# A change to a kernel

A Trainium2 kernel in Tile. Each change is traced through the code before it is run; then its result is given, and at the end why.

## The inputs

From the reference program:

~~~python
D_MODEL = 2048
BATCH = 1
SEQ = 256
DEPTH = 1
D_MIX = D_MODEL
W_ATTN = D_MIX // 4
W_CONV = D_MIX // 4
W_HGRN = D_MIX // 4
W_RET = D_MIX - W_ATTN - W_CONV - W_HGRN
HEAD_DIM = 64
N_ATTN_HEADS = W_ATTN // HEAD_DIM
N_KV_HEADS = 2
WINDOW = 128
ATTN_BLOCK = 128
CONV_WIDTH = 3
HGRN_HEADS = 4
HGRN_DK = W_HGRN // HGRN_HEADS
HGRN_DV = W_HGRN // HGRN_HEADS
HGRN_CHUNK = 64
RET_HEADS = 4
RET_DK = W_RET // RET_HEADS
RET_DV = W_RET // RET_HEADS
RET_CHUNK = 128
N_EXPERTS = 16
N_GROUPS = 4
EXPERTS_PER_GROUP = N_EXPERTS // N_GROUPS
TOP_K = 2
D_EXPERT = 1024
DEEPNORM_ALPHA = (2.0 * DEPTH) ** 0.25
DEEPNORM_BETA = (8.0 * DEPTH) ** -0.25
LN_EPS = 1e-5
HEAD_NORM_EPS = 1e-6
D_IN_PROJ = sum(SPLIT_SIZES)
SPLIT_POINTS = tuple(sum(SPLIT_SIZES[:i + 1]) for i in range(len(SPLIT_SIZES) - 1))
kernel_name = "hybrid_parallel_groups_deepnorm_grouped_moe"
_drawn_inputs = setup_inputs
def setup_inputs(seed: int = 0) -> dict:
    key = jax.random.key(seed)
    ks = jax.random.split(key, 21)
    f32 = jnp.float32
    def nrm(k, shape, scale):
        return jax.random.normal(k, shape, f32) * scale
    gamma0 = 1.0 - 2.0 ** (-5.0 - np.arange(RET_HEADS, dtype=np.float32))
    ret_logit0 = jnp.asarray(np.log(gamma0) - np.log1p(-gamma0), dtype=f32)
    return {
        "x": nrm(ks[0], (BATCH, SEQ, D_MODEL), 1.0),
        "emb_ln_g": 1.0 + nrm(ks[1], (D_MODEL,), 0.02),
        "emb_ln_b": nrm(ks[2], (D_MODEL,), 0.02),
        "w_in": nrm(ks[3], (DEPTH, D_MODEL, D_IN_PROJ), D_MODEL ** -0.5),
        "attn_sink": nrm(ks[4], (DEPTH, N_ATTN_HEADS), 0.5),
        "conv_w": nrm(ks[5], (DEPTH, CONV_WIDTH, W_CONV), CONV_WIDTH ** -0.5),
        "hgrn_lb": nrm(ks[6], (DEPTH, HGRN_HEADS * HGRN_DK), 1.0),
        "hgrn_norm_g": 1.0 + nrm(ks[7], (DEPTH, W_HGRN), 0.02),
        "ret_decay_logit": ret_logit0[None, None, :] + nrm(ks[8], (DEPTH, 2, RET_HEADS), 0.01),
        "ret_norm_g": 1.0 + nrm(ks[9], (DEPTH, W_RET), 0.02),
        "w_out": nrm(ks[10], (DEPTH, D_MIX, D_MODEL), D_MIX ** -0.5 * DEEPNORM_BETA),
        "ln1_g": 1.0 + nrm(ks[11], (DEPTH, D_MODEL), 0.02),
        "ln1_b": nrm(ks[12], (DEPTH, D_MODEL), 0.02),
        "router_w": nrm(ks[13], (D_MODEL, N_EXPERTS), D_MODEL ** -0.5),
        "router_b": nrm(ks[14], (N_EXPERTS,), 0.01),
        "w_gate": nrm(ks[15], (DEPTH, N_EXPERTS, D_MODEL, D_EXPERT), D_MODEL ** -0.5),
        "w_up": nrm(ks[16], (DEPTH, N_EXPERTS, D_MODEL, D_EXPERT), D_MODEL ** -0.5),
        "w_down": nrm(ks[17], (DEPTH, N_EXPERTS, D_EXPERT, D_MODEL), D_EXPERT ** -0.5 * DEEPNORM_BETA),
        "ln2_g": 1.0 + nrm(ks[18], (DEPTH, D_MODEL), 0.02),
        "ln2_b": nrm(ks[19], (DEPTH, D_MODEL), 0.02),
    }
def setup_inputs(seed=0):
    import zlib
    import numpy as np
    out = dict(_drawn_inputs(seed))
    spreads = {}
    factors = {'attn_sink': 92.786,
     'hgrn_norm_g': 23.752,
     'ret_norm_g': 30.106,
     'ln2_g': 22.852,
     'ln2_b': 23.417,
     'router_b': 4.002}
    for name, (base, spread) in spreads.items():
        noise = np.random.default_rng([zlib.crc32(name.encode()), seed]).standard_normal(out[name].shape)
        drawn = base * np.exp(spread * noise) if base else spread * noise
        out[name] = __import__('jax').numpy.asarray(drawn.astype(out[name].dtype))
    for name, factor in factors.items():
        out[name] = (out[name] * factor).astype(out[name].dtype)
    return out
~~~

## The kernel

This version passes the check below. Parts that the changes do not touch are left out, as marked.

~~~python
import math
from contextlib import ExitStack
import concourse.bass as bass
import concourse.tile as tile
from concourse import mybir
from concourse._compat import with_exitstack
from concourse.masks import make_identity
F32 = mybir.dt.float32
F32R = mybir.dt.float32r
BF16 = mybir.dt.bfloat16
I8 = mybir.dt.int8
AF = mybir.ActivationFunctionType
ALU = mybir.AluOpType
AX = mybir.AxisListType
PSUM = bass.MemoryType.PSUM
P = 128
S = 256
D = 2048
KD = D // P
NT = S // P
HEADS = 4
A_HEADS = 8
NE = 16
NG = 4
EG = 4
FE = 1024
CAP = 64
OVF_AT = 4
N_RING_0 = 3
N_RING_A = 11
N_RING_B = 2
N_RING = N_RING_0 + N_RING_A + N_RING_B
WINDOW = 128
LN_EPS = 1e-5
HN_EPS = 1e-6
ALPHA = 2.0 ** 0.25
_SPLIT = dict(a_q=512, a_k=128, a_v=128, c_b=512, c_c=512, c_h=512, g_q=512, g_zf=512, g_zb=512,
              g_i=512, g_o=512, r_q=512, r_k=512, r_v=512, r_g=512)
COL = {}
# ... lines 40 to 43 left out
Y_ATTN, Y_CONV, Y_HGRN, Y_RET = 0, 4, 8, 12
WARM = (12, 12, 3, 3, 22)
AHEAD = (3, 6, 9, 11, 14, 16, 19, 21, 24, 27, 29)
GATHER = {0: ((0, 2), (2, 2)), 2: ((4, 4),), 4: ((8, 4),), 6: ((12, 4),)}
def view(ap, offset, dims):
    return bass.AP(tensor=ap.tensor, offset=ap.offset + offset,
                   ap=[list(ap.ap[0])] + [list(d) for d in dims])
@with_exitstack
def encoder_kernel(ctx, tc, x, emb_ln_g, emb_ln_b, w_in, attn_sink, conv_w, hgrn_lb, hgrn_norm_g,
# ... lines 53 to 55 left out
    V, A, G, T = nc.vector, nc.scalar, nc.gpsimd, nc.tensor
    const = ctx.enter_context(tc.tile_pool(name="const", bufs=1, side="left"))
    stat = ctx.enter_context(tc.tile_pool(name="stat", bufs=4, side="left"))
    acc_pool = ctx.enter_context(tc.tile_pool(name="ps_acc", bufs=4, space=PSUM))
    mix_ps = ctx.enter_context(tc.tile_pool(name="ps_mix", bufs=4, space=PSUM))
    def bank(name):
        return mix_ps.tile([P, 512], F32, name=name, tag="mix")
    def abank(name):
        return acc_pool.tile([P, 512], F32, name=name, tag="acc")
    w_cm = tc.tile_pool(name="wstage", bufs=1, side="left")
    wp = w_cm.__enter__()
    y_cm = tc.tile_pool(name="ypool", bufs=1, side="left")
    yp = y_cm.__enter__()
    ring_0 = ctx.enter_context(tc.tile_pool(name="ring_0", bufs=1, side="right",
                                             reuse_waits="tile"))
    m_cm = tc.tile_pool(name="mixing", bufs=1, side="right")
# ... lines 72 to 79 left out
    def wtile(name):
        if n_ring[0] == N_RING and spare:
            return spare.pop(0)
        i = n_ring[0] % N_RING
        n_ring[0] += 1
        for pool, n in rings:
            if i < n:
                return pool.tile([P, 2048], F32, name=name, tag="w", bufs=n)
            i -= n
    def load_gate_up(e, k0, wi):
        wt = wtile(f"w{wi}_{e}_{k0}").rearrange("p (k f) -> p k f", k=2)
        nc.sync.dma_start(wt, (w_gate, w_up)[wi][0, e, k0 * P:(k0 + 2) * P, :]
                          .rearrange("(k p) f -> p k f", p=P))
        return wt
    def fetch(n):
        for _ in range(n):
            i = len(fetched)
            fetched.append(load_gate_up(0, i // 2 * 2, i % 2))
    x_sb = const.tile([P, NT, D], F32, name="x_sb")
# ... lines 99 to 102 left out
    ident = const.tile([P, P], F32, name="ident")
    make_identity(nc, ident)
    half = const.tile([P, 2 * HEADS], F32, name="half")
    G.memset(half[:], -0.5)
    rows_e = mp.tile([32, P], F32, name="rows_e")
    for i, src in enumerate((emb_ln_g, emb_ln_b)):
        A.dma_start(rows_e[16 * i:16 * i + 16, :], src.rearrange("(k p) -> k p", p=P))
    def wdma(src, k0, c0, n, name):
        raw = wp.tile([P, 2, 512], F32, name=f"raw_{name}", tag="raw", bufs=4)
        nc.sync.dma_start(raw[:, :, :n], src[k0 * P:(k0 + 2) * P, c0:c0 + n]
                          .rearrange("(k p) c -> p k c", p=P))
        return raw
    raws = [wdma(w_in[0], k0, COL["g_zf"], 512, f"g_zf{k0}") for k0 in range(0, 8, 2)]
    NROW = 16 * 4 + 12 + 4 * 3
    rows = const.tile([NROW, P], F32, name="rows")
# ... lines 118 to 123 left out
    dl_bc = const.tile([P, 8], F32, name="dl_bc")
    nc.sync.dma_start(dl_bc[:], ret_decay_logit.rearrange("o a h -> o (a h)").broadcast_to([P, 8]))
    sink_bc = const.tile([P, A_HEADS], F32, name="sink_bc")
    nc.sync.dma_start(sink_bc[:], attn_sink.broadcast_to([P, A_HEADS]))
    rb_bc = const.tile([P, NE], F32, name="rb_bc")
    nc.sync.dma_start(rb_bc[:], router_b.rearrange("(o e) -> o e", o=1).broadcast_to([P, NE]))
    rw_sb = const.tile([P, KD, NE], F32, name="rw_sb")
    nc.sync.dma_start(rw_sb[:], router_w.rearrange("(k p) e -> p k e", p=P))
    def blk(name):
        return mp.tile([P, 1024], F32, name=name, tag="blk", bufs=10)
    def rstd_of(dst, var, eps):
        n = var.shape[-1]
        G.tensor_scalar(dst, var, float(eps), None, op0=ALU.add)
        G.tensor_tensor(out=dst, in0=dst, in1=half[:, :n], op=ALU.pow)
    def affine(i, dst, src, scale, shift):
        if i % 2:
            A.activation(dst, src, AF.Identity, bias=shift, scale=scale)
        else:
            V.tensor_scalar(dst, src, scale, shift, op0=ALU.mult, op1=ALU.add)
    masks = const.tile([P, 7, P], I8, name="masks")
    slot = const.tile([P, CAP], F32, name="slot")
    tri = const.tile([P, P], BF16, name="tri")
    ones_bf = const.tile([P, P], BF16, name="ones_bf")
    ones = const.tile([P, P], F32, name="ones")
    lower = const.tile([P, 4, 4], I8, name="lower")
    cols = const.tile([P, NROW], F32, name="cols")
    lbs = const.tile([P, 4, 4], F32, name="lbs")
    lg = const.tile([P, 8], F32, name="lg")
    dabs = mp.tile([P, 384], F32, name="dabs")
    rpos = mp.tile([P, 384], F32, name="rpos")
    rneg = mp.tile([P, 384], F32, name="rneg")
    def col(base, k):
        return cols[:, base + k:base + k + 1]
    zmask = mp.tile([P, P], I8, name="zmask")
    def level_masks(levels):
        for i in levels:
            m = 1 << i
            mk = masks[:, i, :].rearrange("p (n m) -> p n m", m=m)
            G.affine_select(out=mk, in_=zmask.rearrange("p (n m) -> p n m", m=m),
                            pattern=[[-m, P // m], [0, m]], compare_op=ALU.is_ge, fill=1.0,
                            base=0, channel_multiplier=1)
            G.affine_select(out=mk, in_=mk, pattern=[[m, P // m], [0, m]], compare_op=ALU.is_ge,
                            fill=1.0, base=m - 1, channel_multiplier=-1)
    def router_masks():
        G.iota(slot[:], pattern=[[1, CAP]], base=1, channel_multiplier=0,
               allow_small_or_imprecise_dtypes=True)
        G.memset(ones_bf[:], 1.0)
        G.affine_select(out=tri[:], in_=ones_bf[:], pattern=[[1, P]], compare_op=ALU.is_gt, fill=0.0,
                        base=0, channel_multiplier=-1)
        G.memset(ones[:], 1.0)
        G.affine_select(out=lower[:], in_=zmask[:, :16].rearrange("p (a b) -> p a b", a=4),
                        pattern=[[-1, 4], [1, 4]], compare_op=ALU.is_ge,
                        fill=1.0, base=0, channel_multiplier=0)
    def distances():
        rel = mp.tile([P, 384], F32, name="rel", tag="dec", bufs=2)
        G.iota(rel[:], pattern=[[1, 384]], base=-P, channel_multiplier=-1,
               allow_small_or_imprecise_dtypes=True)
        far = mp.tile([P, 384], F32, name="far", tag="dec", bufs=2)
        G.tensor_scalar(rpos[:], rel[:], 0.0, None, op0=ALU.max)
        G.tensor_scalar(rneg[:], rel[:], -1.0, 0.0, op0=ALU.mult, op1=ALU.max)
        G.tensor_add(dabs[:], rpos[:], rneg[:])
        G.tensor_scalar(far[:], dabs[:], float(WINDOW), 1e30, op0=ALU.is_gt, op1=ALU.mult)
        G.tensor_add(dabs[:], dabs[:], far[:])
    def keep_warm(n):
        pw = bank("pw")
        for _ in range(n):
            T.matmul(pw[:, :P], ident[:], ident[:], start=True, stop=True)
    start = tc.manual_schedule(engines={mybir.EngineType.DVE, mybir.EngineType.Activation})
    start.__enter__()
    cols_e = mp.tile([P, 32], F32, name="cols_e")
    hT_hi = mp.tile([P, KD, S], F32R, name="hT_hi")
    hT_lo = mp.tile([P, KD, S], F32R, name="hT_lo")
    st_e = stat.tile([P, NT, 4, 6], F32, name="st_e", bufs=1)
    mv_e = stat.tile([P, NT, 2], F32, name="mv_e", bufs=1)
    rs_e = stat.tile([P, NT], F32, name="rs_e", bufs=1)
    nmr_e = stat.tile([P, 1], F32, name="nmr_e", bufs=1)
    h32 = {}
    def x_part(t, c):
        return x_sb[:, t, c * 512:(c + 1) * 512]
    def x_stats(t, cs):
        for c in cs:
            V.bn_stats(out=st_e[:, t, c, :], in_=x_part(t, c))
    def x_mean(t):
        V.bn_aggr(out=mv_e[:, t, :], in_=st_e[:, t].rearrange("p a b -> p (a b)"))
        rstd_of(rs_e[:, t:t + 1], mv_e[:, t, 1:2], LN_EPS)
    def x_norm(t, c):
        sl = x_part(t, c)
        if t == 0:
            A.activation(sl, sl, AF.Identity, bias=nmr_e[:], scale=rs_e[:, 0:1])
        else:
            V.tensor_scalar(sl, sl, mv_e[:, 1, 0:1], rs_e[:, 1:2], op0=ALU.subtract, op1=ALU.mult)
    def x_turn(t, c):
        pt = bank(f"pt_x{t}_{c}")
        for j in range(4):
            k = c * 4 + j
            T.transpose(pt[:, j * P:(j + 1) * P], x_sb[:, t, k * P:(k + 1) * P], ident[:])
        h32[t, c] = pt, blk(f"h32_{t}_{c}")[:, :512].rearrange("p (j t) -> p j t", j=4)
    def x_affine(t, c, js, i):
        pt, h = h32[t, c]
        for j in js:
            k = c * 4 + j
            affine(i, h[:, j, :], pt[:, j * P:(j + 1) * P], cols_e[:, k:k + 1],
                   cols_e[:, 16 + k:17 + k])
    def x_hi(t, c, j0=0, n=4):
        k0 = c * 4 + j0
        A.copy(hT_hi[:, k0:k0 + n, t * P:(t + 1) * P], h32[t, c][1][:, j0:j0 + n, :])
    def x_lo(t, c, j0=0, n=4):
        k0 = c * 4 + j0
        (V if t else G).tensor_tensor(out=hT_lo[:, k0:k0 + n, t * P:(t + 1) * P],
                                      in0=h32[t, c][1][:, j0:j0 + n, :],
                                      in1=hT_hi[:, k0:k0 + n, t * P:(t + 1) * P].bitcast(F32),
                                      op=ALU.subtract)
    def w_hi(raw, n, name):
        his = [wp.tile([P, 512], F32R, name=f"hi_{name}_{kk}", tag="hi", bufs=4) for kk in range(2)]
        for kk in range(2):
            A.copy(his[kk][:, :n], raw[:, kk, :n])
        return his
    def w_lo(raw, his, n, name, kks=(0, 1)):
        los = []
        for kk in kks:
            lo = wp.tile([P, 512], F32R, name=f"lo_{name}_{kk}", tag="lo", bufs=4)
            V.tensor_sub(lo[:, :n], raw[:, kk, :n], his[kk][:, :n].bitcast(F32))
            los.append(lo)
        return los
# ... lines 248 to 258 left out
    V.scalar_tensor_tensor(out=nmr_e[:], in0=mv_e[:, 0, 0:1], scalar=-1.0, in1=rs_e[:, 0:1],
                           op0=ALU.mult, op1=ALU.mult)
# ... lines 261 to 267 left out
        def w_split(i):
            raw = raws.pop(0) if raws else wdma(w_in[0], 2 * i, COL["g_zf"], 512, f"g_zf{2 * i}")
            hi = w_hi(raw, 512, f"g_zf{2 * i}")
            return hi, w_lo(raw, hi, 512, f"g_zf{2 * i}")
# ... lines 272 to 324 left out
    def constants():
# ... lines 326 to 336 left out
        lt = mp.tile([P, 3, 8], F32, name="lt")
        V.scalar_tensor_tensor(out=lt[:, 0, :], in0=dl_bc[:], scalar=-1.0, in1=dl_bc[:], op0=ALU.mult,
                               op1=ALU.min)
# ... lines 340 to 350 left out
        V.scalar_tensor_tensor(out=lg[:], in0=lt[:, 2, :], scalar=-2.0, in1=lg[:], op0=ALU.mult,
                               op1=ALU.add)
        yield
    tasks = [constants()]
    def pump():
        while tasks:
            try:
                next(tasks[0])
                return
            except StopIteration:
                tasks.pop(0)
    def drain():
        while tasks:
            pump()
    def wload(src, k0, c0, n, name):
        raw = wdma(src, k0, c0, n, name)
        hi = w_hi(raw, n, name)
        return hi, w_lo(raw, hi, n, name)
    def project(name, ft, tf, chunks=None):
        c0 = COL[name]
# ... lines 371 to 393 left out
    y_hi = yp.tile([P, KD, S], F32R, name="y_hi")
    y_lo = yp.tile([P, KD, S], F32R, name="y_lo")
    def split_y(f, src32, n):
        A.copy(y_hi[:, f:f + n, :], src32)
        V.tensor_sub(y_lo[:, f:f + n, :], src32, y_hi[:, f:f + n, :].bitcast(F32))
    def to_y(name, src, f0, gcol):
        y32 = blk(f"y32_{name}").rearrange("p (f s) -> p f s", f=4)
        for fp in range(2):
# ... lines 402 to 415 left out
    def to_tokens(name, acct):
        o = blk(name).rearrange("p (t f) -> p t f", t=NT)
        for t in range(NT):
            A.copy(o[:, t, :], acct[t][:])
        return o
    def silu_gate(name, acct):
        o = blk(f"s_{name}").rearrange("p (t f) -> p t f", t=NT)
        for t in range(NT):
            A.activation(o[:, t, :], acct[t][:], AF.Sigmoid)
            V.tensor_mul(o[:, t, :], o[:, t, :], acct[t][:])
        return o
    QQ = mp.tile([P, 2, HEADS, S], F32, name="QQ", tag="big", bufs=1)
    KK = ring_0.tile([P, 2, HEADS, S], F32, name="KK", tag="w", bufs=N_RING_0)
    TT = []
    for d, name in ((0, "g_zf"), (1, "g_zb")):
        accs, _ = project(name, 4, 0, None if d else first_chunks())
# ... lines 432 to 443 left out
    accs, _ = project("g_q", 4, 0)
# ... lines 445 to 447 left out
        sl = slice(2 * i, 2 * i + 2)
# ... lines 449 to 469 left out
            def part(arr, j, side):
                return view(arr[:, j, 0, :], side * m, [[2 * m, n2], [1, m]])
            def tot(arr, side, n):
                return view(arr[:, 0, :], side * m, [[2 * m, n2], [0, n]])
# ... lines 474 to 508 left out
    def hgrn_out(gi, sgo):
        yh = blk("yh").rearrange("p (t f) -> p t f", t=NT)
        for b in range(NT):
# ... lines 512 to 517 left out
            ms = stat.tile([P, HEADS], F32, name=f"ms_h{b}", tag="ms")
            sq = mp.tile([P, 512], F32, name=f"sq_h{b}", tag="tmp", bufs=2)
# ... lines 520 to 536 left out
    _, acct = project("g_i", 0, 512)
    fetch(1)
    gi = to_tokens("gi", acct)
    _, acct = project("g_o", 0, 512)
    sgo = silu_gate("g_o", acct)
    tasks.append(hgrn_out(gi, sgo))
    def attention(aq, ak, av):
        def scores(g, b):
            sc = blk(f"sc{b}{g}").rearrange("p (h s) -> p h s", h=4)
            ps = [bank(f"ps{b}{g}{j}") for j in range(2)]
            for hp in range(2):
                for j in range(2):
                    T.matmul(ps[j][:, hp * S:(hp + 1) * S],
                             aq[64 * j:64 * j + 64, g * 2 + hp, b * P:(b + 1) * P],
                             ak[64 * j:64 * j + 64, g, :], start=True, stop=True)
            for hp in range(2):
                for j in range(2):
                    h = g * 4 + hp * 2 + j
                    V.scalar_tensor_tensor(out=sc[:, hp * 2 + j, :],
                                           in0=dabs[:, (1 - b) * P:(1 - b) * P + S],
                                           scalar=-8.0 * 2.0 ** (-(h + 1)),
                                           in1=ps[j][:, hp * S:(hp + 1) * S], op0=ALU.mult,
                                           op1=ALU.add)
            mx = stat.tile([P, 4], F32, name=f"mx{b}{g}", tag="mx")
# ... lines 561 to 563 left out
            es = stat.tile([P, 4], F32, name=f"es{b}{g}", tag="es")
# ... lines 565 to 567 left out
            den = stat.tile([P, 4], F32, name=f"den{b}{g}", tag="den")
            for hh in range(4):
                A.activation(sc[:, hh, :], sc[:, hh, :], AF.Exp, bias=mx[:, hh:hh + 1],
                             scale=0.125, accum_out=den[:, hh:hh + 1])
            V.tensor_add(den[:], den[:], es[:])
            V.reciprocal(den[:], den[:])
# ... lines 574 to 576 left out
        def transposed(g, b, sc, pT):
            for hp in range(2):
                pp = bank(f"pp{b}{g}{hp}")
                for hh in range(2):
                    for sb in range(NT):
                        T.transpose(pp[:, (hh * 2 + sb) * P:(hh * 2 + sb + 1) * P],
                                    sc[:, hp * 2 + hh, sb * P:(sb + 1) * P], ident[:])
                V.tensor_copy(pT[hp][:, :, :, b, :], pp.rearrange("p (h s t) -> p h s t", h=2, s=NT))
        def weighted(g, pT):
            po = bank(f"pa{g}")
            for hp in range(2):
                for j in range(2):
                    for sb in range(NT):
                        T.matmul(po[64 * j:64 * j + 64, hp * S:(hp + 1) * S],
                                 av[:, sb, g * 64:(g + 1) * 64],
                                 pT[hp][:, j, sb].rearrange("p b t -> p (b t)"),
                                 start=(sb == 0), stop=(sb == NT - 1))
            split_y(Y_ATTN + 2 * g, po.rearrange("p (f s) -> p f s", f=2), 2)
        held = []
        for g in range(2):
            pT = [blk(f"pT{g}{hp}").rearrange("p (h s b t) -> p h s b t", h=2, s=NT, b=NT)
                  for hp in range(2)]
            for b in range(NT):
# ... lines 600 to 602 left out
                if held:
                    held.pop(0)()
                    yield
                held.append(lambda g=g, b=b, sc=sc, pT=pT: transposed(g, b, sc, pT))
            held.append(lambda g=g, pT=pT: weighted(g, pT))
        yield
        yield
# ... lines 610 to 612 left out
    accs, _ = project("a_q", 4, 0)
    aq = blk("aq").rearrange("p (f s) -> p f s", f=4)
    for i in range(2):
        A.copy(aq[:, 2 * i:2 * i + 2, :].rearrange("p f s -> p (f s)"), accs[i][:])
    accs, _ = project("a_k", 2, 0)
    akv = blk("akv")
    ak = akv[:, :512].rearrange("p (g s) -> p g s", g=2)
    av = akv[:, 512:768].rearrange("p (t f) -> p t f", t=NT)
    vT = akv[:, 768:1024]
    A.copy(vT, accs[0][:, S:2 * S])
    for g in range(2):
        for hf in range(2):
            A.copy(ak[64 * hf:64 * hf + 64, g, :], accs[0][64 * g:64 * g + 64, :S])
    def value_rows():
        pt = bank("pt_v")
        for t in range(NT):
            T.transpose(pt[:, t * P:(t + 1) * P], vT[:, t * P:(t + 1) * P], ident[:])
        A.copy(akv[:, 512:768], pt[:, :S])
        yield
    tasks.append(value_rows())
    tasks.append(attention(aq, ak, av))
    for c in range(4):
        for par, op in ((emb_ln_g, ALU.mult), (emb_ln_b, ALU.add)):
            bc = mp.tile([P, 512], F32, name=f"bc{c}{op}", tag="tmp", bufs=2)
# ... lines 637 to 641 left out
    def ret_scores(rq, rk, Aret):
        for h in range(HEADS):
            dec = mp.tile([P, 384], F32, name=f"dec{h}", tag="dec", bufs=2)
# ... lines 645 to 648 left out
            V.tensor_add(dec[:, P:2 * P], dec[:, P:2 * P], ident[:])
            pr = bank(f"pr{h}")
            for b in range(NT):
                T.matmul(pr[:, b * S:(b + 1) * S], rk[:, h, b * P:(b + 1) * P], rq[:, h, :],
# ... lines 653 to 657 left out
    def ret_out(Aret, rv, srg):
        yr = blk("yr").rearrange("p (t f) -> p t f", t=NT)
        for b in range(NT):
            po = bank(f"pr_o{b}")
            for h in range(HEADS):
                o = po[:, h * P:(h + 1) * P]
# ... lines 664 to 666 left out
            st = stat.tile([P, HEADS, 6], F32, name=f"st_r{b}", tag="st")
            mv = stat.tile([P, HEADS, 2], F32, name=f"mv_r{b}", tag="mvh")
            for h in range(HEADS):
                V.bn_stats(out=st[:, h, :], in_=po[:, h * P:(h + 1) * P])
                V.bn_aggr(out=mv[:, h, :], in_=st[:, h, :])
            rs = stat.tile([P, HEADS], F32, name=f"rs_r{b}", tag="ms")
# ... lines 673 to 685 left out
    accs, _ = project("r_q", 4, 0)
    rq = blk("rq").rearrange("p (h s) -> p h s", h=HEADS)
    for i in range(2):
        A.copy(rq[:, 2 * i:2 * i + 2, :].rearrange("p h s -> p (h s)"), accs[i][:])
    accs, _ = project("r_k", 4, 0)
    rk = blk("rk").rearrange("p (h s) -> p h s", h=HEADS)
    for i in range(2):
        A.mul(rk[:, 2 * i:2 * i + 2, :].rearrange("p h s -> p (h s)"), accs[i][:], float(P) ** -0.5)
    Aret = mp.tile([P, HEADS, NT, S], F32, name="Aret", tag="big", bufs=1)
    tasks.append(ret_scores(rq, rk, Aret))
    _, acct = project("r_v", 0, 512)
    rv = to_tokens("rv", acct)
    _, acct = project("r_g", 0, 512)
    srg = silu_gate("r_g", acct)
    tasks.append(ret_out(Aret, rv, srg))
    fetch(1)
    grw = const.tile([P, KD, 2, NE], F32, name="grw")
    rsum = const.tile([P, 2, NE], F32, name="rsum")
    def router_sums():
# ... lines 705 to 708 left out
        ksum = stat.tile([P, 2, NE], F32, name="ksum", tag="ksum", bufs=1)
        V.reduce_sum(ksum[:], grw.rearrange("p k i e -> p i e k"), axis=AX.X)
        yield
        pl = bank("prs")
        T.matmul(pl[:, :2 * NE], ones[:], ksum.rearrange("p i e -> p (i e)"), start=True, stop=True)
        V.tensor_copy(rsum[:, 0, :], pl[:, :NE])
        V.tensor_add(rsum[:, 1, :], pl[:, NE:2 * NE], rb_bc[:])
        yield
    tasks.append(router_sums())
    accs, _ = project("c_c", 4, 0)
    cc = blk("cc").rearrange("p (f s) -> p f s", f=4)
    for i in range(2):
        A.copy(cc[:, 2 * i:2 * i + 2, :].rearrange("p f s -> p (f s)"), accs[i][:])
    accs, _ = project("c_h", 4, 0)
    for i in range(2):
        sl = cc[:, 2 * i:2 * i + 2, :].rearrange("p f s -> p (f s)")
        V.tensor_mul(sl, sl, accs[i][:])
    cv = blk("cv").rearrange("p (f s) -> p f s", f=4)
    def convolution():
        for f in range(4):
            w = [col(R_CW, 4 * j + f) for j in range(3)]
            V.tensor_scalar(cv[:, f, 0:1], cc[:, f, 0:1], w[1], None, op0=ALU.mult)
            V.tensor_scalar(cv[:, f, 1:S], cc[:, f, 0:S - 1], w[0], None, op0=ALU.mult)
            V.scalar_tensor_tensor(out=cv[:, f, 1:S], in0=cc[:, f, 1:S], scalar=w[1],
                                   in1=cv[:, f, 1:S], op0=ALU.mult, op1=ALU.add)
            V.scalar_tensor_tensor(out=cv[:, f, 0:S - 1], in0=cc[:, f, 1:S], scalar=w[2],
                                   in1=cv[:, f, 0:S - 1], op0=ALU.mult, op1=ALU.add)
            yield
    tasks.append(convolution())
    accs, _ = project("c_b", 4, 0)
    drain()
    for i in range(2):
        sl = cv[:, 2 * i:2 * i + 2, :].rearrange("p f s -> p (f s)")
# ... lines 742 to 744 left out
    ring_a = ctx.enter_context(tc.tile_pool(name="ring_a", bufs=1, side="right",
                                             reuse_waits="tile"))
    rings.append((ring_a, N_RING_A))
    pre_cm = tc.tile_pool(name="pre", bufs=1, side="right")
    pre = pre_cm.__enter__()
    st1 = const.tile([P, NT, 4, 6], F32, name="st1")
    rlog = const.tile([P, NT, NE], F32, name="rlog")
    strips = const.tile([P, NE], F32, name="strips")
    V.reduce_sum(strips[:], ident.rearrange("p (j e) -> p e j", j=4)[:, :NE, :], axis=AX.X)
    logT = []
    def router_part(n):
        preT = pre.tile([P, NT, 512], F32, name=f"preT{n}", tag="preT")
        for t in range(NT):
            pt = bank(f"ppt{n}{t}")
            for j in range(4):
                T.transpose(pt[:, j * P:(j + 1) * P],
                            x_sb[:, t, n * 512 + j * P:n * 512 + (j + 1) * P], ident[:])
            A.copy(preT[:, t, :], pt[:])
        yield
        if n == 0:
            logT.append(bank("plogT"))
        for j in range(4):
            T.matmul(logT[0][32 * j:32 * j + 32, :S],
# ... lines 768 to 770 left out
    warm = const.tile([P, 1], F32, name="warm")
    A.activation(warm[:], y_hi[:, Y_CONV, 0:1].bitcast(F32), AF.Exp, scale=0.0)
    korder = [8, 10, 12, 14, 0, 2, 4, 6]
    for n in range(4):
        acct = [abank(f"wo{n}_{t}") for t in range(NT)]
        for k0 in korder:
            hi, lo = wload(w_out[0], k0, n * 512, 512, f"o{n}_{k0}")
# ... lines 778 to 793 left out
        for t in range(NT):
            V.bn_stats(out=st1[:, t, n, :], in_=x_sb[:, t, n * 512:(n + 1) * 512])
        tasks.append(router_part(n))
    drain()
    logS = pre.tile([P, NT, 512], F32, name="logS", tag="preT")[:, 0, :S]
    V.tensor_copy(logS, logT[0][:, :S])
    pl = bank("plog")
    for t in range(NT):
        T.matmul(pl[:, t * NE:(t + 1) * NE], logS[:, t * P:(t + 1) * P], strips[:], start=True,
# ... lines 803 to 807 left out
    ring_b = ctx.enter_context(tc.tile_pool(name="ring_b", bufs=1, side="left", reuse_waits="tile"))
    rings.append((ring_b, N_RING_B))
    mo = ctx.enter_context(tc.tile_pool(name="moe", bufs=2, side="left", reuse_waits="tile"))
    mv1 = const.tile([P, NT, 2], F32, name="mv1")
    for t in range(NT):
        V.bn_aggr(out=mv1[:, t, :], in_=st1[:, t].rearrange("p a b -> p (a b)"))
    rs1 = const.tile([P, NT], F32, name="rs1")
    rstd_of(rs1[:], mv1[:, :, 1], LN_EPS)
    nmr1 = const.tile([P, NT], F32, name="nmr1")
    V.scalar_tensor_tensor(out=nmr1[:], in0=mv1[:, :, 0], scalar=-1.0, in1=rs1[:], op0=ALU.mult,
                           op1=ALU.mult)
    def bc_last(ap2, n):
        return ap2.rearrange("p (a o) -> p a o", o=1).to_broadcast([P, ap2.shape[-1], n])
    rt = const.tile([P, 4, NT], F32, name="rt")
    for t in range(NT):
        V.scalar_tensor_tensor(out=rlog[:, t, :], in0=rsum[:, 0, :], scalar=mv1[:, t, 0:1],
                               in1=pl[:, t * NE:(t + 1) * NE], op0=ALU.mult, op1=ALU.subtract)
        V.scalar_tensor_tensor(out=rlog[:, t, :], in0=rlog[:, t, :], scalar=rs1[:, t:t + 1],
                               in1=rsum[:, 1, :], op0=ALU.mult, op1=ALU.subtract)
    V.tensor_reduce(out=rt[:, 0, :], in_=rlog[:], axis=AX.X, op=ALU.min)
    def rows_norm(c):
        for t in range(NT):
            sl = x_sb[:, t, c * 512:(c + 1) * 512]
            A.activation(sl, sl, AF.Identity, bias=nmr1[:, t:t + 1], scale=rs1[:, t:t + 1])
# ... lines 832 to 839 left out
    prob = const.tile([P, NT, NE], F32, name="prob")
    V.tensor_tensor(out=prob[:], in0=rlog[:], in1=bc_last(rt[:, 1, :], NE), op=ALU.mult)
    cmp2 = mo.tile([P, 512], F32, name="cmp2", tag="hh")
    cmp_a, cmp_b = [cmp2[:, 128 * i:128 * i + 128].rearrange("p (n a b) -> p n a b", a=4, b=4)
                    for i in range(2)]
    def ranks(dst, vals, n):
        other = view(vals, 0, [[4, n], [0, 4], [1, 4]])
        mine = view(vals, 0, [[4, n], [1, 4], [0, 4]])
        V.tensor_tensor(out=cmp_a[:, :n], in0=other, in1=mine, op=ALU.is_gt)
        V.tensor_tensor(out=cmp_b[:, :n], in0=other, in1=mine, op=ALU.is_ge)
        V.copy_predicated(cmp_a[:, :n], view(lower[:], 0, [[0, n], [4, 4], [1, 4]]), cmp_b[:, :n])
        V.reduce_sum(dst, cmp_a[:, :n], axis=AX.X)
    probg = prob.rearrange("p t (g e) -> p (t g) e", g=NG)
    rank = const.tile([P, 8, 4], F32, name="rank")
    ranks(rank[:], prob[:, 0, :], 8)
    comb = const.tile([P, 8, 4], F32, name="comb")
    V.scalar_tensor_tensor(out=comb[:], in0=rank[:], scalar=1.5, in1=probg, op0=ALU.is_lt,
                           op1=ALU.mult)
    V.tensor_scalar(rank[:], rank[:], 1.5, None, op0=ALU.is_lt)
    gsc = const.tile([P, 8], F32, name="gsc")
    V.reduce_sum(gsc[:], comb[:], axis=AX.X)
    grank = const.tile([P, 2, 4], F32, name="grank")
    ranks(grank[:], gsc[:], 2)
    sel = const.tile([P, 8, 4], BF16, name="sel")
    gr8 = bc_last(grank.rearrange("p t g -> p (t g)"), 4)
    V.scalar_tensor_tensor(out=sel[:], in0=gr8, scalar=0.5, in1=rank[:], op0=ALU.is_lt, op1=ALU.mult)
    sel_te = sel.rearrange("p (t g) e -> p t (g e)", t=NT)
    pp = bank("ppos")
    T.matmul(pp[:, :NE], tri[:], sel_te[:, 0, :], start=True, stop=True)
    T.matmul(pp[:, NE:2 * NE], ones_bf[:], sel_te[:, 0, :], start=True, stop=False)
# ... lines 870 to 872 left out
    V.scalar_tensor_tensor(out=rank[:], in0=gr8, scalar=0.5, in1=rank[:], op0=ALU.is_lt,
                           op1=ALU.mult)
    sel32 = rank.rearrange("p (t g) e -> p t (g e)", t=NT)
    posm = const.tile([P, NT, NE], F32, name="posm")
    V.scalar_tensor_tensor(out=posm[:], in0=pp[:, :2 * NE].rearrange("p (t e) -> p t e", t=NT),
                           scalar=1.0, in1=sel32, op0=ALU.add, op1=ALU.mult)
    def gather(pr):
        hot = mo.tile([P, NT, 2, CAP], F32, name=f"hot{pr}", tag="hot", bufs=3)
        V.tensor_tensor(out=hot[:], in0=view(slot[:], 0, [[0, NT], [0, 2], [1, CAP]]),
                        in1=view(posm[:, 0, :], 2 * pr, [[NE, NT], [1, 2], [0, CAP]]),
                        op=ALU.is_equal)
        xg = mo.tile([P, KD, P], F32, name=f"xg{pr}", tag="xg")
        def rows_of(k0, n=4):
            pt = bank(f"pg{pr}_{k0}")
            for j in range(n):
                k = k0 + j
                for t in range(NT):
                    T.matmul(pt[:, j * P:(j + 1) * P], x_sb[:, t, k * P:(k + 1) * P],
                             hot[:, t].rearrange("p e s -> p (e s)"), start=(t == 0),
                             stop=(t == NT - 1))
            for j in range(n):
                k = k0 + j
                affine(j, xg[:, k, :], pt[:, j * P:(j + 1) * P], col(R_1G, k), col(R_1B, k))
        return hot, xg, rows_of
    def gate_up(e, xg, before=None):
        ei = e % 2
        pgu = [abank(f"p{n}{e}") for n in ("g", "u")]
        for k0 in range(0, KD, 2):
            if before is not None:
                before(k0)
            for wi in range(2):
                i = k0 + wi
                wt = fetched[i] if e == 0 and i < len(fetched) else load_gate_up(e, k0, wi)
                for kk in range(2):
                    k = k0 + kk
                    for hf in range(2):
                        T.matmul(pgu[wi][64 * hf:64 * hf + 64, :], xg[:, k, ei * CAP:(ei + 1) * CAP],
                                 wt[:, kk, hf * 512:(hf + 1) * 512], start=(k == 0),
                                 stop=(k == KD - 1))
        return pgu
    hot, xg, rows_of = gather(0)
    accum = mo.tile([P, NT, D], F32, name="accum_w", tag="accum", bufs=1)
    spare += [mo.tile([P, D], F32, name="yy_w", tag="yy", bufs=1)[:],
              mo.tile([P, D], F32, name="xg_w", tag="xg")[:], accum[:, 0, :], accum[:, 1, :]]
# ... lines 917 to 922 left out
    V.tensor_tensor(out=comb_te, in0=comb_te, in1=bc_last(rt[:, 2, :], NE), op=ALU.mult)
    cmax = const.tile([P, 1], F32, name="cmax")
    V.reduce_max(cmax[:], pp[:, 2 * NE:3 * NE], axis=AX.X)
    cmax_i = const.tile([P, 1], mybir.dt.int32, name="cmax_i")
    V.tensor_copy(cmax_i[:], cmax[:])
    crest = const.tile([P, NT, NE], F32, name="crest")
    V.scalar_tensor_tensor(out=crest[:], in0=posm[:], scalar=CAP + 0.5, in1=comb_te, op0=ALU.is_gt,
                           op1=ALU.mult)
    def bcast_row(name, base, c):
        pb = bank(name)
        for j in range(4):
            r = base + c * 4 + j
            T.matmul(pb[:, j * P:(j + 1) * P], ident[:NROW, r:r + 1].to_broadcast([NROW, P]),
                     rows[:], start=True, stop=True)
        return pb
    def start_accum():
        for c in range(4):
            sl = slice(c * 512, (c + 1) * 512)
            pb = bcast_row(f"b1g{c}", R_1G, c)
            for t in range(NT):
                V.scalar_tensor_tensor(out=accum[:, t, sl], in0=x_sb[:, t, sl], scalar=ALPHA,
                                       in1=pb[:], op0=ALU.mult, op1=ALU.mult)
            pb = bcast_row(f"b1b{c}", R_1B, c)
            for t in range(NT):
                V.scalar_tensor_tensor(out=accum[:, t, sl], in0=pb[:], scalar=ALPHA,
                                       in1=accum[:, t, sl], op0=ALU.mult, op1=ALU.add)
    eid = const.tile([P, NE], F32, name="eid")
    G.iota(eid[:], pattern=[[1, NE]], base=0, channel_multiplier=0,
           allow_small_or_imprecise_dtypes=True)
    def overflow(t, ht):
        for c in range(4):
            pt = bank(f"opt{t}{c}")
            for j in range(4):
                k = c * 4 + j
# ... lines 957 to 960 left out
        cur = const.tile([P, 1], F32, name=f"ocur{t}")
        V.memset(cur[:], 0.0)
        with tc.For_i(0, NE, 1) as e:
            oh = mo.tile([P, NE], F32, name=f"ooh{t}", tag="ct")
            ce = mo.tile([P, 1], F32, name=f"oce{t}", tag="ct")
# ... lines 966 to 969 left out
            hid = mo.tile([P, 8, P], F32, name=f"ohid{t}", tag="yy", bufs=1)
            def ow(src, name):
                wt = mo.tile([P, 512], F32, name=name, tag="hh")
                nc.sync.dma_start(wt.rearrange("p (o f) -> p o f", o=1),
                                  src.rearrange("o p f -> p o f"))
                return wt
            for fh in range(2):
                pgu = [abank(f"op{n}{t}{fh}") for n in ("g", "u")]
                for k in range(KD):
                    for wi, w in ((0, w_gate), (1, w_up)):
                        wt = ow(w[0, bass.ds(e, 1), k * P:(k + 1) * P, fh * 512:(fh + 1) * 512],
                                f"ow{t}{wi}_{fh}_{k}")
                        for f in range(4):
                            T.matmul(pgu[wi][:, f * P:(f + 1) * P], wt[:, f * P:(f + 1) * P],
                                     ht[:, k, :], start=(k == 0 and f == 0), stop=(k == KD - 1),
                                     skip_group_check=True)
                hv = hid[:, fh * 4:fh * 4 + 4, :].rearrange("p f s -> p (f s)")
# ... lines 987 to 989 left out
            for c in range(4):
                po = bank(f"opo{t}{c}")
                for f in range(8):
                    wt = ow(w_down[0, bass.ds(e, 1), f * P:(f + 1) * P, c * 512:(c + 1) * 512],
                            f"owd{t}{c}{f}")
                    T.matmul(po[:], hid[:, f, :], wt[:], start=(f == 0), stop=(f == 7))
                sl = accum[:, t, c * 512:(c + 1) * 512]
                V.scalar_tensor_tensor(out=sl, in0=po[:], scalar=ce[:, 0:1], in1=sl, op0=ALU.mult,
                                       op1=ALU.add)
    def hidden(e, pgu):
        hh = mo.tile([P, 512], F32, name=f"hh{e}", tag="hh")
        A.activation(hh[:], pgu[0][:], AF.Sigmoid)
        V.tensor_mul(hh[:], hh[:], pgu[0][:])
        V.tensor_mul(hh[:], hh[:], pgu[1][:])
        pt = bank(f"pht{e}")
        for j in range(4):
            T.transpose(pt[:, j * P:(j + 1) * P], hh[:, j * P:(j + 1) * P], ident[:])
        hT = mo.tile([P, 4, P], F32, name=f"hT{e}", tag="hT", bufs=1)
        A.copy(hT.rearrange("p j s -> p (j s)"), pt[:])
        return hT
    def down(e, hT, yy):
        p0 = 64 * (e % 2)
        pd = [abank(f"pd{b}{e}") for b in range(2)]
        for fc in range(8):
            wt = wtile(f"wd_{e}_{fc}")
            nc.sync.dma_start(wt[:], w_down[0, e, fc * P:(fc + 1) * P, :])
            hf, j = fc // 4, fc % 4
            for b in range(2):
                for dh in range(2):
                    T.matmul(pd[b][64 * dh:64 * dh + 64, :], hT[:, j, 64 * hf:64 * hf + 64],
                             wt[:, (2 * b + dh) * 512:(2 * b + dh + 1) * 512], start=(fc == 0),
                             stop=(fc == 7))
        for b in range(2):
            for dh in range(2):
                dst = yy[p0:p0 + 64, (2 * b + dh) * 512:(2 * b + dh + 1) * 512]
                (A.copy if dh else V.tensor_copy)(dst, pd[b][64 * dh:64 * dh + 64, :])
    def weights_of(pr, hot, dup=None):
        hc = mo.tile([P, NT, 2, CAP], F32, name=f"hc{pr}{dup}", tag="hot", bufs=3)
        for i in range(2):
            e = i if dup is None else dup
            V.tensor_tensor(out=hc[:, :, i, :], in0=hot[:, :, e, :],
                            in1=view(comb[:, 0, :], 2 * pr + e, [[NE, NT], [0, CAP]]), op=ALU.mult)
        pt = bank(f"pct{pr}{dup}")
        for t in range(NT):
            T.transpose(pt[:, t * P:(t + 1) * P], hc[:, t].rearrange("p e s -> p (e s)"), ident[:])
        ct = mo.tile([P, S], F32, name=f"ct{pr}{dup}", tag="ct")
        V.tensor_copy(ct[:], pt[:, :S])
        return ct
    def scatter(name, ct, yy, n):
        for c in range(4):
            for t in range(NT):
                ps = bank(f"psc{name}_{t}{c}")
                T.matmul(ps[:], ct[:n, t * P:(t + 1) * P], yy[:n, c * 512:(c + 1) * 512], start=True,
                         stop=True)
                sl = accum[:, t, c * 512:(c + 1) * 512]
                V.tensor_add(sl, sl, ps[:])
    NP = NE // 2
    pending = None
    for pr in range(NP):
        if pr == OVF_AT:
# ... lines 1050 to 1052 left out
            with tc.If(n_max > CAP):
                ht = mo.tile([P, KD, P], F32, name="ohT", tag="xg")
# ... lines 1055 to 1057 left out
        if pr > 0:
            pgu = gate_up(2 * pr, xg)
        ct = weights_of(pr, hot, 0 if lastp else None)
        hT = hidden(2 * pr, pgu)
        if pending is not None:
            scatter(*pending)
        yy = mo.tile([P, D], F32, name=f"yy{pr}", tag="yy", bufs=1)
        down(2 * pr, hT, yy)
        if pr == 0:
            accum = mo.tile([P, NT, D], F32, name="accum", tag="accum", bufs=1)
            start_accum()
        if lastp:
            g2b2 = []
            def before(k0):
                if k0 == 4:
                    scatter("l0", ct, yy, 64)
                elif k0 in (8, 12):
                    gb = wtile(f"ln2_{k0}")
                    for i in range(4):
                        pb = bcast_row(f"b2{k0}{i}", R_2G if k0 == 8 else R_2B, i)
                        A.copy(gb[:, i * 512:(i + 1) * 512], pb[:])
                    g2b2.append(gb)
            pgu = gate_up(2 * pr + 1, xg, before)
            ct = weights_of(pr, hot, 1)
        else:
            pgu = gate_up(2 * pr + 1, xg)
            hot_n, xg_n, rows_of = gather(pr + 1)
            for k0 in range(0, KD, 4):
                rows_of(k0)
        hT = hidden(2 * pr + 1, pgu)
        if not lastp:
            down(2 * pr + 1, hT, yy)
            pending = (f"{pr}", ct, yy, P)
            hot, xg = hot_n, xg_n
    e = NE - 1
    st2 = const.tile([P, NT, 4, 6], F32, name="st2")
    wl = []
    for c in range(4):
        for q in range(2):
            wt = wtile(f"wl_{c}{q}").rearrange("p (k f) -> p k f", k=4)
            nc.sync.dma_start(wt, w_down[0, e, q * 512:(q + 1) * 512, c * 512:(c + 1) * 512]
                              .rearrange("(k p) f -> p k f", p=P))
            wl.append(wt)
    def last_scatter(c, pd):
        yl = mo.tile([P, 512], F32, name=f"yl{c}", tag="hh")[:, :S]
        A.copy(yl, pd[:, :S])
        for dh in range(2):
            ps = bank(f"psl{c}{dh}")
            for t in range(NT):
                T.matmul(ps[:, t * S:(t + 1) * S], ct[64 * dh:64 * dh + 64, t * P:(t + 1) * P],
                         yl[64 * dh:64 * dh + 64, :], start=True, stop=True)
            sl = accum[:, :, c * 512 + dh * S:c * 512 + (dh + 1) * S]
            V.tensor_add(sl, sl, ps.rearrange("p (t f) -> p t f", t=NT))
        for t in range(NT):
            V.bn_stats(out=st2[:, t, c, :], in_=accum[:, t, c * 512:(c + 1) * 512])
    pds = [abank(f"pdl{c}") for c in range(4)]
    with tc.manual_schedule(engines={mybir.EngineType.PE}):
        for i in range(8):
            c, q = i // 2, i % 2
            for j in range(4):
                for dh in range(2):
                    T.matmul(pds[c][64 * dh:64 * dh + 64, :S], hT[:, j, 64 * q:64 * q + 64],
                             wl[i][:, j, dh * S:(dh + 1) * S], start=(q == 0 and j == 0),
                             stop=(q == 1 and j == 3))
            if q == 0 and c > 0:
                last_scatter(c - 1, pds[c - 1])
        last_scatter(3, pds[3])
    mv2 = const.tile([P, NT, 2], F32, name="mv2")
    for t in range(NT):
        V.bn_aggr(out=mv2[:, t, :], in_=st2[:, t].rearrange("p a b -> p (a b)"))
    rs2 = const.tile([P, NT], F32, name="rs2")
    rstd_of(rs2[:], mv2[:, :, 1], LN_EPS)
    nmr2 = const.tile([P, NT], F32, name="nmr2")
    V.scalar_tensor_tensor(out=nmr2[:], in0=mv2[:, :, 0], scalar=-1.0, in1=rs2[:], op0=ALU.mult,
                           op1=ALU.mult)
    for c, t in ((0, 0), (0, 1), (1, 0), (1, 1), (2, 0), (3, 0), (3, 1), (2, 1)):
        if True:
            cs = slice(c * 512, (c + 1) * 512)
            sl = accum[:, t, cs]
            if 2 * c + t < 5:
                A.activation(sl, sl, AF.Identity, bias=nmr2[:, t:t + 1], scale=rs2[:, t:t + 1])
                V.tensor_mul(sl, sl, g2b2[0][:, cs])
                G.tensor_add(sl, sl, g2b2[1][:, cs])
            else:
                V.scalar_tensor_tensor(out=sl, in0=sl, scalar=mv2[:, t, 0:1], in1=g2b2[0][:, cs],
                                       op0=ALU.subtract, op1=ALU.mult)
                V.scalar_tensor_tensor(out=sl, in0=sl, scalar=rs2[:, t:t + 1], in1=g2b2[1][:, cs],
                                       op0=ALU.mult, op1=ALU.add)
            (nc.sync if t else A).dma_start(out[0, t * P:(t + 1) * P, cs], sl)
_INS = ['x', 'emb_ln_g', 'emb_ln_b', 'w_in', 'attn_sink', 'conv_w', 'hgrn_lb', 'hgrn_norm_g',
        'ret_decay_logit', 'ret_norm_g', 'w_out', 'ln1_g', 'ln1_b', 'router_w', 'router_b',
        'w_gate', 'w_up', 'w_down', 'ln2_g', 'ln2_b']
def kernel(**inputs):
    import numpy as np
    import concourse.bacc as bacc
    from concourse.bass_utils import run_bass_kernel_spmd
    nc = bacc.Bacc("TRN2", target_bir_lowering=False, num_devices=1)
    arrays, args = {}, []
    for name in _INS:
        a = np.ascontiguousarray(inputs[name])
        arrays[f"in_{name}"] = a
        args.append(nc.dram_tensor(f"in_{name}", a.shape, mybir.dt.from_np(a.dtype),
                                   kind="ExternalInput").ap())
    args.append(nc.dram_tensor("out_0", (1, S, D), F32, kind="ExternalOutput").ap())
# ... lines 1162 to 1166 left out
~~~

## The check

Each version is built for the chip and then run in the instruction-level simulator with its race detector on. The run must end, and the outputs must be finite and agree with the reference within bounds. A version can fail by a data race, a semaphore race, a deadlock, NaN or inf, wrong values, a read of memory that it has not written, or a refusal by the build. The simulator fills memory that was never written with NaN and refuses most reads of bytes that still belong to an earlier tile. Tile gives a tile its slot at its first write; tiles of one tag take their slots in the order in which the code first writes them, while other ready work may be reordered; a deadlock over slots is found when the kernel is built.

## Change 1, to the kernel above

~~~diff
--- before.py
+++ after.py
@@ -1090,38 +1090,49 @@
             pending = (f"{pr}", ct, yy, P)
             hot, xg = hot_n, xg_n
     e = NE - 1
-    st2 = const.tile([P, NT, 4, 6], F32, name="st2")
+    st2 = const.tile([P, NT, 8, 6], F32, name="st2")
+    blocks = [(0, 512), (512, 512), (1024, 512), (1536, 256), (1792, 256)]
     wl = []
-    for c in range(4):
+    for c0, w in blocks:
         for q in range(2):
-            wt = wtile(f"wl_{c}{q}").rearrange("p (k f) -> p k f", k=4)
-            nc.sync.dma_start(wt, w_down[0, e, q * 512:(q + 1) * 512, c * 512:(c + 1) * 512]
+            wt = wtile(f"wl_{c0}{q}")[:, :4 * w].rearrange("p (k f) -> p k f", k=4)
+            nc.sync.dma_start(wt, w_down[0, e, q * 512:(q + 1) * 512, c0:c0 + w]
                               .rearrange("(k p) f -> p k f", p=P))
             wl.append(wt)
-    def last_scatter(c, pd):
-        yl = mo.tile([P, 512], F32, name=f"yl{c}", tag="hh")[:, :S]
-        A.copy(yl, pd[:, :S])
+    def last_scatter(c0, w, pd):
+        hw = w // 2
+        yl = mo.tile([P, 512], F32, name=f"yl{c0}", tag="hh")[:, :hw]
+        A.copy(yl, pd[:, :hw])
         for dh in range(2):
-            ps = bank(f"psl{c}{dh}")
+            if dh == 0 or w == 512:
+                ps = bank(f"psl{c0}{dh}")
+                f0 = 0
             for t in range(NT):
-                T.matmul(ps[:, t * S:(t + 1) * S], ct[64 * dh:64 * dh + 64, t * P:(t + 1) * P],
+                T.matmul(ps[:, t * S + f0:t * S + f0 + hw],
+                         ct[64 * dh:64 * dh + 64, t * P:(t + 1) * P],
                          yl[64 * dh:64 * dh + 64, :], start=True, stop=True)
-            sl = accum[:, :, c * 512 + dh * S:c * 512 + (dh + 1) * S]
-            V.tensor_add(sl, sl, ps.rearrange("p (t f) -> p t f", t=NT))
-        for t in range(NT):
-            V.bn_stats(out=st2[:, t, c, :], in_=accum[:, t, c * 512:(c + 1) * 512])
-    pds = [abank(f"pdl{c}") for c in range(4)]
+            f0 += hw
+            if f0 == S:
+                sl = accum[:, :, c0 + (dh + 1) * hw - S:c0 + (dh + 1) * hw]
+                V.tensor_add(sl, sl, ps.rearrange("p (t f) -> p t f", t=NT))
+        for i in range(c0 // S, (c0 + w) // S):
+            for t in range(NT):
+                V.bn_stats(out=st2[:, t, i, :], in_=accum[:, t, i * S:(i + 1) * S])
+    pds = [abank(f"pdl{c0}") for c0, _ in blocks[:4]]
+    pds.append(pds[3])
     with tc.manual_schedule(engines={mybir.EngineType.PE}):
-        for i in range(8):
-            c, q = i // 2, i % 2
+        for i in range(2 * len(blocks)):
+            b, q = i // 2, i % 2
+            hw = blocks[b][1] // 2
+            p0 = P if b == 4 else 0
             for j in range(4):
                 for dh in range(2):
-                    T.matmul(pds[c][64 * dh:64 * dh + 64, :S], hT[:, j, 64 * q:64 * q + 64],
-                             wl[i][:, j, dh * S:(dh + 1) * S], start=(q == 0 and j == 0),
-                             stop=(q == 1 and j == 3))
-            if q == 0 and c > 0:
-                last_scatter(c - 1, pds[c - 1])
-        last_scatter(3, pds[3])
+                    T.matmul(pds[b][64 * dh:64 * dh + 64, p0:p0 + hw],
+                             hT[:, j, 64 * q:64 * q + 64], wl[i][:, j, dh * hw:(dh + 1) * hw],
+                             start=(q == 0 and j == 0), stop=(q == 1 and j == 3))
+            if q == 0 and b > 0:
+                last_scatter(*blocks[b - 1], pds[b - 1])
+        last_scatter(*blocks[4], pds[4][:, P:])
     mv2 = const.tile([P, NT, 2], F32, name="mv2")
     for t in range(NT):
         V.bn_aggr(out=mv2[:, t, :], in_=st2[:, t].rearrange("p a b -> p (a b)"))
~~~

### Trace

1. The hunk, part by part.
- `st2` grows from `[P, NT, 4, 6]` to `[P, NT, 8, 6]`.
- `blocks` splits the last 512 columns into two of 256. Tag "w" gets ten loads instead of eight, and the last four use `[:, :1024]`.
- `last_scatter(c0, w, pd)`: `hw` is 256 or 128. For `w == 256` one "mix" bank `ps` takes both `dh` halves, followed by one `tensor_add`. `bn_stats` runs on 256-column pieces.
- `pds[4]` is `pds[3]`, written at column offset `P`.
- The manual PE loop runs ten trips instead of eight.

2. Loads. For (1536, 256), `wt` is `[:, :1024]` viewed as `[128, 4, 256]`. The source `w_down[0, 15, q*512:(q+1)*512, 1536:1792]` rearranges to `[128, 4, 256]`, so the shapes agree. For (1792, 256) the columns end at 2048, inside D. The matmul reads `wl[i][:, j, dh*128:(dh+1)*128]`, inside the loaded 256 columns.

Can ten tiles starve the ring? `N_RING` is 3 + 11 + 2 = 16, and `wtile` advances one index per call. The two `g2b2` tiles must live to the end. After `ln2_8` (taken at `k0 == 8`) the calls are:
- four gate/up loads (k0 = 8, 10);
- `ln2_12`;
- four loads (k0 = 12, 14);
- the ten `wl` tiles.

The `wl` tiles are therefore calls 10 to 19 after `ln2_8`. The old eight were calls 10 to 17, which already passes distance 16, so a fixed index-to-slot mapping cannot be what happens. Slots come from each tag's free pool, so a held tile only shrinks its pool by one. The worst case is `ring_b` with 2 slots, which cannot hold both `g2b2` tiles, because they are five calls apart and `ring_b` covers two neighbouring indices. Every pool keeps a slot that turns over as PE consumes `wl` in order. The starting value of `n_ring` depends on omitted lines.

3. The shared accumulator bank, trips i = 6 to 9.
- i = 6 (b = 3, q = 0): `start` at j = 0 writes columns 0:128, with dh = 0 on partitions 0:64 and dh = 1 on 64:128.
- i = 7 (q = 1): accumulates and ends with `stop` at j = 3.
- i = 8 (b = 4, q = 0, `p0` = 128): `start` again in the same bank, on columns 128:256.

Does that spoil block 3? The Trainium skill, "PSUM — Partial Sum Buffer", states that a first matmul clears the written-bits of its bank and quadrants but not the data. Block 3's group closed at i = 7, so nothing accumulates onto it later. Next, `last_scatter(1536, 256, pds[3])` runs `A.copy(yl, pd[:, :128])` in the middle of block 4's group. ScalarE writes and reads do not change the bits, and i = 9 adds onto columns 128:256, whose bits i = 8 set. The copy and the matmuls run on two engines within one tile, so Tile orders them by bank: the copy follows i = 8, and i = 9 follows the copy. The copy needs a "hh" slot. It takes the slot of `yl512`, whose readers were issued after i = 4, so no cycle forms.

4. Row tiles among the `pds` writes. The stationary operand `hT[:, j, 64*q:64*q+64]` spans all 128 partitions, so it has a single row position. The two `dh` outputs are column tiles on disjoint partitions. These writes are safe in one bank.

5. Indices in `last_scatter` for w = 512, c0 = 0. Each `dh` takes a fresh bank with `f0 = 0`. The writes cover `t*256 : t*256+256`, then `f0` becomes 256 = S. `sl` is columns 0:256 for dh = 0 and 256:512 for dh = 1, as in the old code.

6. Indices for w = 256, c0 = 1536, hw = 128.
- dh = 0: new bank `psl15360`, columns 0:128 (t = 0) and 256:384 (t = 1). `f0` becomes 128, so there is no add.
- dh = 1: the same `ps`, columns 128:256 and 384:512. `f0` becomes 256.
- `sl` = 1536 + 256 − 256 = 1536 up to 1792.

All 512 columns are written before the add reads them. In `pd`, partitions 0:64 hold columns c0:c0+128 and partitions 64:128 hold c0+128:c0+256, which matches the placement by `f0`. For c0 = 1792, `pds[4][:, P:][:, :128]` is columns 128:256 and `sl` is 1792:2048. Each matmul has its own `start` and `stop`, so no sum is lost to cleared bits.

7. Neighbours on PE for w = 256. The four matmuls are issued back to back:
- The dh = 0 pair reads `ct[0:64, ...]` and `yl[0:64, :]`: K = 64, row position 0.
- The dh = 1 pair reads `ct[64:128, ...]` and `yl[64:128, :]`: row position 64.

The Trainium skill, "TensorE: Matmul & The Clock Gate", states that the row position follows the operands' start partition and that matmuls in different row groups run concurrently. It also states that they start and end in program order, which still allows overlap. Both pairs output M = 128, so they write all four quadrants of the one bank `psl15360`.

Does anything separate (dh = 0, t = 1) from (dh = 1, t = 0)? The `bank()` call is skipped by `if dh == 0 or w == 512`. The `tensor_add` is skipped by `if f0 == S`, so no VectorE access lies between them. Both depend on the same `A.copy`. Tile gives two TensorE instructions queue order only, and `manual_schedule` fixes the order without adding a completion wait.

The Trainium skill, "PSUM — Partial Sum Buffer", states that different row tiles must not access one bank at the same time and that software must synchronise them. It reports a collision error at four or more fp32 columns per matmul, and disjoint columns do not avoid it. These matmuls write 128 columns each. The old code gave each `dh` its own `bank(f"psl{c}{dh}")`, and `scores` likewise uses `ps[j]` per row half. The change removes that separation, leaving an unordered bank conflict.

8. Statistics. The ranges of `i` are 0–1, 2–3, 4–5, then 6 (1536//256 to 1792//256) and 7. All eight entries per `t` are written before `bn_aggr`, each over 256 columns and each after its add. `st2` grows by 192 bytes per partition, from 192 to 384. The SBUF total cannot be formed from the printed lines. "mix" allocations in this section stay at eight (six plus two), each released by its add.

9. Forecast. Shapes, indices, accumulation bits and coverage all close. The ring count depends on omitted lines but shows no cycle, and the space growth is small. The one fault is in step 7, and it is present on every schedule. It should first be met after trip i = 8, in `last_scatter(1536, 256, ...)`, and again for c0 = 1792. The version is expected to fail as a PSUM bank conflict between two row tiles. A build-time refusal of the same pattern is the lesser possibility.

Verdict before the run: it fails with a data race (chance of passing: 10 in 100).

### Result

The version failed with a data race.

~~~text
PsumBankConflict: PSUM bank conflict (core 0): PE WRITE(psl15360_9952) and the earlier PE WRITE(psl15360_9952) both use PSUM bank 4, partitions 0-31, and nothing orders them: the earlier instruction is PE instruction #4989 and engine PE is only synchronized with PE instructions through #4987. PSUM collision: two Tensor Engine matmuls from different row tiles (stationary operands at SBUF partitions 0 and 64, tiling mode 64x128) write the same PSUM bank quadrant (partitions 0-127 and 0-127) without ordering. The PE array runs different row tiles of one tiling mode concurrently; on trn2 this is NRT error 1004 (PSUM_COLLISION) at 4 or more fp32 columns per matmul and silently wrong sums at 1-2 columns.
Prior Instruction I-9954 :  PE Matmult out=[dt.float32@psl15360_9952_set+256:[[512, 128], [1, 128]]] in=[dt.float32@yl1536_9950_set:[[512, 64], [1, 128]], dt.float32@ct71_9796_set+128:[[256, 64], [1, 128]]] start_tensor_calc=True stop_tensor_calc=True tile_size=(64, 128) tile_position=(0, 0) 
Current Instruction I-9955 :  PE Matmult out=[dt.float32@psl15360_9952_set+128:[[512, 128], [1, 128]]] in=[dt.float32@yl1536_9950_set+32768:[[512, 64], [1, 128]], dt.float32@ct71_9796_set+16384:[[256, 64], [1, 128]]] start_tensor_calc=True stop_tensor_calc=True tile_size=(64, 128) tile_position=(64, 0) 
~~~

## Trying a fix

Step 7 found this. The message's I-9954 writes psl15360 at +256 (dh = 0, t = 1, row 0); I-9955 writes at +128 (dh = 1, t = 0, row 64). PE is synchronized only through #4987, before #4989. Each dh needs its own bank and add.

~~~diff
--- before.py
+++ after.py
@@ -1105,15 +1105,11 @@
         A.copy(yl, pd[:, :hw])
         for dh in range(2):
-            if dh == 0 or w == 512:
-                ps = bank(f"psl{c0}{dh}")
-                f0 = 0
+            ps = bank(f"psl{c0}{dh}")
             for t in range(NT):
-                T.matmul(ps[:, t * S + f0:t * S + f0 + hw],
+                T.matmul(ps[:, t * S:t * S + hw],
                          ct[64 * dh:64 * dh + 64, t * P:(t + 1) * P],
                          yl[64 * dh:64 * dh + 64, :], start=True, stop=True)
-            f0 += hw
-            if f0 == S:
-                sl = accum[:, :, c0 + (dh + 1) * hw - S:c0 + (dh + 1) * hw]
-                V.tensor_add(sl, sl, ps.rearrange("p (t f) -> p t f", t=NT))
+            sl = accum[:, :, c0 + dh * hw:c0 + (dh + 1) * hw]
+            V.tensor_add(sl, sl, ps.rearrange("p (t f) -> p t f", t=NT)[:, :, :hw])
         for i in range(c0 // S, (c0 + w) // S):
             for t in range(NT):
~~~

Both matmuls into each psl bank now share one row position, at c0 = 1536 and at 1792. The add reads only the hw columns written per t, so no stale word is read. The section takes ten mix tiles instead of eight through four slots, each freed by its add before later statistics, so no cycle is expected. The shared pds[3] bank remains the main risk: the failed run did not reach its last reads. Chance of passing: 90 in 100.

The patched version passed the check.

The run confirms the forecast: the check passes with a `bank` and an add for each `dh`; the patched version was not run on a chip. The patch cures the fault, because each `psl` tile now has writers from one row tile. It gives up the shared bank and single add of each 256-column block, so the section takes ten "mix" tiles instead of eight. Both such blocks go through the mended function.

## Why change 1 failed

The deciding rule is the PSUM rule cited in step 7: different row tiles must not access one bank at the same time, and software must synchronise them. Queue order does not do that. The same matmul stood in the passing kernel, protected by a fresh `bank(f"psl{c}{dh}")` for each `dh`.

A chip would be harmed too (not run): the message reports error 1004 on trn2 for matmuls of this width.

The trace in hindsight. Step 7 decided it and holds.

Step 2 rested on left-out lines for the starting value of `n_ring` and argued from free pools. Its statement that `wtile` advances one index per call is false for a call that returns a `spare` tile; none of the calls it counts does, because `n_ring[0]` is past `N_RING` by then. Step 8 could not form the SBUF total. The version was built and ran up to the conflict, which settles both doubts and the build refusal raised in step 9.

The trace named no second fault. The patched version keeps the ten `wl` loads, the shared `pds[3]` bank of step 3 and the eight-entry `st2`, so the simulator accepts those. On a chip they are not run.

To carry over. When a change merges matmul outputs into one PSUM tile, compare the start partitions of each matmul's SBUF operands. Writes from different row tiles of one tiling mode into one bank and quadrant can collide even on disjoint columns, unless a wait or an explicit drain separates them.
